# S5 state-space trunk with GLU, feed-forward layers, short convolution and modulation

A Trainium2 kernel in raw Bass, and a series of changes to it. Each change is traced through the code, then its result is given.

The kernel drives five instruction streams by hand with semaphores between engines and drains within one. The sync engine brings weight units into the two slots of `RAW`, GpSimd splits each into an F32R high part `WH` and a remainder `WL`, and the tensor engine multiplies them into PSUM banks; the scalar engine evacuates those that `up_unit` fills. A first loop over `KC` = 8 blocks builds the S5 tables in `PKA` and `KR` and stores them to `pack_dram` and `k0_dram`. A second loop reloads them and runs the chunked state scan, after which come the GLU rows, layer norms, feed-forward phases and the short convolution. Counters such as `s_up`, `s_ev`, `s_pk` and `s_wt` tell each engine when a bank or buffer has been written or read.

## The inputs

The reference program's inputs, by name, type and shape:

~~~text
x_prompt: float32 [1, 1024, 1024]
x_sample: float32 [8, 1, 1024]
c_prompt: float32 [1, 1024]
c_sample: float32 [8, 1024]
state_s5_re: float32 [1, 8, 64, 64]
state_s5_im: float32 [1, 8, 64, 64]
state_conv: float32 [1, 8, 2, 1024]
state_ffn: float32 [2, 8, 2, 5632]
w_ada: float32 [1024, 12288]
b_ada: float32 [12288]
s5_w_in: float32 [1, 1024, 1024]
s5_lam_re: float32 [1, 64, 64]
s5_lam_im: float32 [1, 64, 64]
s5_log_dt: float32 [1, 64]
s5_b_re: float32 [1, 64, 64, 16]
s5_b_im: float32 [1, 64, 64, 16]
s5_c_re: float32 [1, 64, 16, 64]
s5_c_im: float32 [1, 64, 16, 64]
s5_d: float32 [1, 1024]
s5_w_glu: float32 [1, 1024, 2048]
sc_w_in: float32 [1, 1024, 3072]
sc_conv_w: float32 [1, 3, 1024]
sc_w_out: float32 [1, 1024, 1024]
ffn_w_up: float32 [2, 1024, 5632]
ffn_conv_w: float32 [2, 3, 5632]
ffn_conv_b: float32 [2, 5632]
ffn_w_down: float32 [2, 2816, 1024]
ln_g: float32 [2, 2, 1024]
ln_b: float32 [2, 2, 1024]
~~~

## The kernel

This version passes the check below. Parts that the changes do not touch are left out, as marked.

~~~python
import math
from contextlib import ExitStack
import numpy as np
import concourse.bass as bass
from concourse import mybir
F32 = mybir.dt.float32
F32R = mybir.dt.float32r
I32 = mybir.dt.int32
ALU = mybir.AluOpType
ACT = mybir.ActivationFunctionType
D = 1024
KC = 8
SEQ = 1024
NS = 8
NT = SEQ + NS
TH = NT // 3
PT2 = SEQ - 2 * TH
DFF = 2816
FC = DFF // 128
G = 64
GC = 16
P = 64
NP_ = G // 2
L = 8
NCH = SEQ // L
ALPHA = 4.0 ** 0.25
EPS = 1e-5
U_S5, U_GLU, U_UP, U_SC = 8, 16, 4, 6
NU = U_S5 + U_GLU + 2 * (FC * 2 + FC) + 8 * 3 + 8
UP_GLU = U_S5
UP_F0 = UP_GLU + U_GLU
UP_SC = UP_F0 + 2 * FC
UP_F1 = UP_SC + 24
N_GLU = U_S5
N_F0 = N_GLU + U_GLU
N_SC = N_F0 + 3 * FC
# ... lines 37 to 40 left out
PK = 1024 + 1152 + 1024 + 256 + 256
PK_WT, PK_CA, PK_ROT, PK_BD, PK_CD = 0, 1024, 2176, 3200, 3456
KPH = 9
def bc(ap, shape):
    return ap.to_broadcast(shape)
def trunk_kernel(nc, xT, cT, wada, bada, wstream, lam, bT, cS, dT, h0T, ident, eye16, pmask, lnp,
                 cwf, cwc, stf, stc, yT, sfin, ssm, fb, fs1, cb, cs1):
    ctx = ExitStack()
    with ctx:
        def sem(name):
            return ctx.enter_context(nc.semaphore(name))
        def sb(name, shape, dt=F32, stack=ctx):
            return stack.enter_context(nc.sbuf_tensor(name, shape, dt))
        pack_dram = nc.dram_tensor("s5_pack", (KC, 128, PK), F32, kind="Internal").ap()
        k0_dram = nc.dram_tensor("s5_k0", (KC, 128, 128), F32, kind="Internal").ap()
        HH = sb("HH", [128, KC, NT], F32R)
        HL = sb("HL", [128, KC, NT], F32R)
        RAW = sb("RAW", [128, 2, 1024])
        WH = sb("WH", [128, 4, 1024], F32R)
        WL = sb("WL", [128, 4, 1024], F32R)
        MOD = sb("MOD", [128, 96, 9])
        BADA = sb("BADA", [128, 96])
        SC = sb("SC", [128, KC, 9])
        IDN = sb("IDN", [128, 128])
        ONES = sb("ONES", [128, 128])
        ZERO = sb("ZERO", [128, 1])
        LNP = sb("LNP", [128, 4, 2, KC])
        LC = sb("LC", [128, 4, KC])
        CWC = sb("CWC", [128, KC, 3])
        STC = sb("STC", [128, KC, 2, NS])
        CB = sb("CB", [128, KC, 10])
        early = ExitStack()
        UALL = sb("UALL", [128, KC, NT], F32, early)
        ADA = sb("ADA", [128, 4, 1024], F32, early)
        AP_ = sb("AP_", [128, 2, NP_, KPH], F32, early)
        RHO = sb("RHO", [128, NP_], F32, early)
        H0 = sb("H0", [128, 2, NP_, NS], F32, early)
        SSM = H0
        SFIN = sb("SFIN", [128, 2, NP_], F32, early)
        DSK = sb("DSK", [128, KC], F32, early)
        E16 = sb("E16", [128, GC], F32, early)
        PM = sb("PM", [128, 4, NS], F32, early)
        ea = ExitStack()
        PKA = sb("PKA", [128, PK], F32, ea)
        LAM = sb("LAM", [128, 3, NP_], F32, ea)
        BR = sb("BR", [128, 2, NP_, GC], F32, ea)
        CR = sb("CR", [128, 2, NP_, GC], F32, ea)
        BB = sb("BB", [128, 2, NP_, GC], F32, ea)
        AR = sb("AR", [128, 2, NP_, L], F32, ea)
        UP7 = sb("UP7", [128, 2, 7, NP_], F32, ea)
        Q = sb("Q", [128, 24, NP_], F32, ea)
        QI = sb("QI", [128, NP_], I32, ea)
        BD = sb("BD", [128, 2, 4, 2, GC], F32, ea)
        KR = sb("KR", [128, 128], F32, ea)
        TP = sb("TP", [128, 2, 4 * KPH * GC], F32, ea)
        RP = sb("RP", [128, 256], F32, ea)
        XSA, XT = UALL[:, 6, :], UALL[:, 7, :]
        RT = [Q[:, 8 * i:8 * (i + 1), :].rearrange("p a b -> p (a b)") for i in range(3)] + [RP[:, :]]
# ... lines 99 to 101 left out
        PKB = sb("PKB", [128, PK], F32, eb)
        UF = sb("UF", [128, L, NCH], F32, eb)
        UTOK = sb("UTOK", [128, 8, L, GC], F32, eb)
        UT = sb("UT", [128, 8, NCH], F32, eb)
        TQ = sb("TQ", [128, 4, 4, NCH], F32, eb)
        GS = sb("GS", [128, 2, 4, NCH + 1], F32, eb)
        TT = sb("TT", [128, 8, 128], F32, eb)
        UM = sb("UM", [128, 4, NS], F32, eb)
        SQ_ = sb("SQ_", [128, 8, 4 * NS], F32, eb)
        YT = UTOK[:, :, :, :].rearrange("p a b c -> p (a b c)").rearrange("p (s n) -> p s n", s=L)
        eb.close()
        early.close()
        X = sb("X", [128, KC, NT])
        GH = sb("GH", [128, 4, NT], F32R)
        GL = sb("GL", [128, 4, NT], F32R)
        ROWS = sb("ROWS", [128, 4, NT + 2])
        CWF = sb("CWF", [128, FC, 2, 4])
        STF = sb("STF", [128, FC * 2, 2, NS])
        FB = sb("FB", [128, FC * 2, 10])
        FSA = sb("FSA", [128, KC, NS])
        SMP = sb("SMP", [128, 2, KC, NS])
# ... lines 123 to 125 left out
        LSQ = rows_flat[:, 0:KC * TH].rearrange("p (k t) -> p k t", k=KC)
        LT = rows_flat[:, KC * TH:KC * TH + 4 * TH].rearrange("p (k t) -> p k t", k=4)
        BK = [ctx.enter_context(nc.psum_tensor(f"bank{i}", [128, 512], F32)) for i in range(8)]
# ... lines 129 to 200 left out
        N_CST = 15
        block = ctx.enter_context(nc.Block())
        @block.sync
        def _(sp):
            for dst, src in ((SC[:, :, :], cT), (BADA[:, :], bada), (IDN[:, :], ident), (LNP[:, :, :, :], lnp),
                             (LAM[:, :, :], lam), (BR[:, 0], bT[0]), (BR[:, 1], bT[1]), (CR[:, 0], cS[0]),
                             (CR[:, 1], cS[1]), (H0[:, :, :, :], h0T), (DSK[:, :], dT), (E16[:, :], eye16),
                             (PM[:, :, :], pmask), (CWC[:, :, :], cwc), (STC[:, :, :, :], stc)):
                sp.dma_start(dst, src).then_inc(s_cst, 16)
            def load_unit(n, slot):
                sp.wait_ge(s_unit, n - 1)
                sp.dma_start(RAW[:, slot, :], wstream[bass.ds(n, 1), :, :].rearrange("a p n -> p (a n)"))\
                    .then_inc(s_raw[slot], 16)
            def load_ada(blk, slot, first=False):
                if not first:
                    sp.wait_ge(s_ada, blk - 3)
                sp.dma_start(ADA[:, slot, :], wada[bass.ds(blk, 1), :, :].rearrange("a p n -> p (a n)"))\
                    .then_inc(s_adain[slot], 16)
            for b in range(4):
                load_ada(b, b, first=True)
            for n in range(2):
                sp.dma_start(RAW[:, n, :], wstream[n, :, :]).then_inc(s_raw[n], 16)
            with sp.Fori(1, 4) as g:
                for b in range(4):
                    load_ada(4 * g + b, b)
            sp.dma_start(XSA[:, :], xT[:, 0, :]).then_inc(s_xin, 16)
            with sp.Fori(1, KC) as k:
                sp.wait_ge(s_xfree, k)
                sp.dma_start(XSA[:, :], xT[:, bass.ds(k, 1), :].rearrange("p a n -> p (a n)")).then_inc(s_xin, 16)
            load_unit(2, 0)
            load_unit(3, 1)
            with sp.Fori(0, KC // 2) as a:
                for q in range(2):
                    j = 2 * a + q
                    load_unit(j + 4, q)
                    sp.wait_ge(s_kr, j + 1)
                    sp.dma_start(k0_dram[bass.ds(j, 1), :, :].rearrange("a p n -> p (a n)"), KR[:, :]).then_inc(s_krd, 16)
                    sp.wait_ge(s_wtev, 2 * (j + 1))
                    sp.wait_ge(s_bdtev, j + 1)
                    sp.wait_ge(s_rtab, j + 1)
                    sp.wait_ge(s_bd, j + 1)
                    sp.dma_start(pack_dram[bass.ds(j, 1), :, :].rearrange("a p n -> p (a n)"), PKA[:, :]).then_inc(s_pk, 16)
            sp.wait_ge(s_krd, 16 * KC)
            sp.wait_ge(s_pk, 16 * KC)
            sp.wait_ge(s_ones, 3)
            def load_pack(j, at, n, s):
                sp.dma_start(PKB[:, at:at + n],
                             pack_dram[bass.ds(j, 1), :, at:at + n].rearrange("a p n -> p (a n)")).then_inc(s, 16)
            def s5_loads(j, first):
                if not first:
                    sp.wait_ge(s_e, j)
                    sp.wait_ge(s_bu, j)
                load_pack(j, PK_WT, 1024, s_wtl)
                load_pack(j, PK_BD, 256, s_wtl)
                if not first:
                    sp.wait_ge(s_tu, j)
                kd = k0_dram[bass.ds(j, 1), :, :].rearrange("a (g c) n -> c (a g) n", c=GC)
# ... lines 258 to 278 left out
            with sp.Fori(0, 4) as a:
                for b in range(4):
                    load_ada(80 + 4 * a + b, b)
                    load_unit(12 + 4 * a + b, b % 2)
            with sp.Fori(14, NU // 2) as a:
                for b in range(2):
                    load_unit(2 * a + b, b)
            sp.wait_ge(s_y2, 3)
            sp.dma_start(yT, X[:, :, :]).then_inc(s_out, 16)
            sp.dma_start(cb, CB[:, :, :]).then_inc(s_out, 16)
            sp.dma_start(cs1, STC[:, :, 1, :]).then_inc(s_out, 16)
            sp.dma_start(fb[1], FB[:, :, :]).then_inc(s_out, 16)
            sp.dma_start(fs1[1], STF[:, :, 1, :]).then_inc(s_out, 16)
            sp.wait_ge(s_out, 16 * 7)
        @block.gpsimd
        def _(pool):
            pool.memset(ZERO[:, :], 0.0)
            pool.memset(ONES[:, :], 1.0 / D).then_inc(s_ones, 1)
            pool.drain()
            def split_unit(n, slot):
                pool.wait_ge(s_raw[slot % 2], 8 * (n - slot % 2) + 16)
                pool.tensor_tensor(WH[:, slot, :], RAW[:, slot % 2, :], bc(ZERO[:, :], [128, 1024]), ALU.add).then_inc(s_hi, 1)
                pool.wait_ge(s_hi, n + 1)
                pool.tensor_tensor(WL[:, slot, :], RAW[:, slot % 2, :], WH[:, slot, :].bitcast(F32), ALU.subtract)\
                    .then_inc(s_unit, 1)
            R = PKA[:, PK_ROT:PK_ROT + 1024].rearrange("p (a b c) -> p a b c", a=2, b=4)
            pool.memset(R[:, 0, :, 0:1], 1.0)
            pool.memset(R[:, 1, :, 0:1], 0.0)
            pool.drain()
            def rotations(j):
                for lv in range(7):
                    m = 1 << lv
                    ur, ui = (bc(UP7[:, pl, lv, bass.ds(4 * j, 4)].unsqueeze(2), [128, 4, m]) for pl in range(2))
                    t = [RT[i][:, 0:4 * m].rearrange("p (a b) -> p a b", a=4) for i in range(4)]
                    pool.tensor_tensor(t[0], R[:, 0, :, 0:m], ur, ALU.mult)
                    pool.tensor_tensor(t[1], R[:, 1, :, 0:m], ui, ALU.mult)
                    pool.tensor_tensor(t[2], R[:, 0, :, 0:m], ui, ALU.mult)
                    pool.tensor_tensor(t[3], R[:, 1, :, 0:m], ur, ALU.mult)
                    pool.drain()
                    pool.tensor_tensor(R[:, 0, :, m:2 * m], t[0], t[1], ALU.subtract)
                    last = pool.tensor_tensor(R[:, 1, :, m:2 * m], t[2], t[3], ALU.add)
                    if lv < 6:
                        pool.drain()
                last.then_inc(s_rtab, 1)
            for n in range(4):
                split_unit(n, n)
            pool.wait_ge(s_pw, 1)
            with pool.Fori(0, 2) as a:
                for q in range(4):
                    pool.wait_ge(s_pk, 64 * a + 16 * q)
                    rotations(4 * a + q)
                    pool.wait_ge(s_up, 12 * a + 3 * (q + 1))
                    split_unit(4 + 4 * a + q, q)
            pool.wait_ge(s_krd, 16 * KC)
            pool.wait_ge(s_pk, 16 * KC)
            pool.memset(TT[:, :, :], 0.0).then_inc(s_ones, 1)
            pool.memset(GS[:, :, :, 0:1], 0.0).then_inc(s_ones, 1)
            with pool.Fori(0, 3) as a:
                for b in range(4):
                    pool.wait_ge(s_up, 3 * (4 * a + b) + 3 * 9)
                    split_unit(12 + 4 * a + b, b)
            def users():
                out = [(s_up, 3 * (n + 1)) for n in range(N_F0)]
                def phase(up, dn, groups, ups):
                    seq, u, g = [], up, 0
                    def ups_(k):
                        nonlocal u
                        for _ in range(k):
                            u += 1
                            seq.append((s_up, 3 * u))
# ... lines 349 to 360 left out
            def straight(lo, hi):
                for n in range(lo, hi):
                    pool.wait_ge(*used[n - 4])
                    split_unit(n, n % 4)
            def looped(lo, count):
                with pool.Fori(0, count) as a:
                    for q in range(12):
                        s, v = used[lo + q - 4]
                        step = 24 if s is s_up else 48
                        assert used[lo + q - 4 + 12 * (count - 1)] == (s, v + step * (count - 1))
                        pool.wait_ge(s, v + step * a)
                        split_unit(lo + q + 12 * a, (lo + q) % 4)
# ... lines 373 to 378 left out
        def _(pe):
            pe.wait_ge(s_cst, 16 * N_CST)
            pe.wait_ge(s_silu, 1)
            pe.wait_ge(s_ones, 1)
            def ada_block(blk, slot, bank, col, inst):
                pe.wait_ge(s_adain[slot], 16 * inst)
                for k in range(KC):
                    m = pe.matmul(BK[bank][:, bass.ds(col, 9)], ADA[:, slot, 128 * k:128 * (k + 1)], SC[:, k, :],
                                  start=k == 0, stop=k == KC - 1)
                m.then_inc(s_ada, 1)
            def up_unit(n, slot, u, wait_bank=True, h_from=None):
                pe.wait_ge(s_unit, n + 1)
                par = slot % 2
                for t in range(3):
# ... lines 393 to 397 left out
                    for k in range(KC):
# ... lines 399 to 403 left out
                        m = pe.matmul(o, wl, hh, start=False, stop=k == KC - 1)
                    m.then_inc(s_up, 1)
            def down_pair(n, slot, d, chunks_ready, g0):
                pe.wait_ge(s_unit, n + 2)
                pe.wait_ge(s_g2, chunks_ready)
# ... lines 409 to 424 left out
            def s5_param(j):
                pe.wait_ge(s_w, j + 1)
                for pl in range(2):
                    for q in range(4):
                        m = pe.transpose(BK[6 + pl][:, 128 * q:128 * (q + 1)],
                                         W2[:, pl, q].rearrange("p s c -> p (s c)"), IDN[:, :])
                    m.then_inc(s_wt, 1)
                pe.wait_ge(s_bd, j + 1)
                pe.wait_ge(s_wtev, 2 * j + 1)
                for q in range(4):
                    for pl in range(2):
                        m = pe.matmul(BK[6][32 * q:32 * (q + 1), 0:128], BD[:, pl, q].rearrange("p a c -> p (a c)"),
                                      PKA[:, PK_CA + 576 * pl + 144 * q:PK_CA + 576 * pl + 144 * q + 128],
                                      start=pl == 0, stop=pl == 1)
                m.then_inc(s_k0, 1)
                pe.wait_ge(s_wtev, 2 * j + 2)
                for pl in range(2):
                    m = pe.transpose(BK[7][:, 128 * pl:128 * (pl + 1)], BD[:, pl].rearrange("p a b c -> p (a b c)"), IDN[:, :])
                m.then_inc(s_bdt, 1)
            pe.wait_ge(s_adaev, 1)
            pe.wait_ge(s_xfree, KC)
            for n in range(KC):
                up_unit(n, n % 4, n, wait_bank=n >= 2)
                if n:
                    pe.wait_ge(s_bdtev, n)
                    pe.wait_ge(s_kr, n)
                s5_param(n)
            def s5_inputs(j, ada):
                pe.wait_ge(s_uf, j + 1)
                if ada is not None:
                    pe.wait_ge(s_hl, ada)
                for h in range(2):
                    for q in range(4):
                        m = pe.transpose(BK[4 + h][:, 128 * q:128 * (q + 1)], UF[:, 4 * h + q, :], IDN[:, :])
                    m.then_inc(s_tok, 1)
                if ada is not None:
                    for b in range(4):
                        ada_block(None, b, 7, 9 * b, 5 + 2 * ada)
                pe.wait_ge(s_tokev, 2 * j + 2)
                for h in range(2):
                    for q in range(4):
                        m = pe.transpose(BK[4 + h][:, 128 * q:128 * (q + 1)],
                                         UTOK[:, 4 * h + q].rearrange("p s c -> p (s c)"), IDN[:, :])
                    m.then_inc(s_ut, 1)
                if ada is not None:
                    for b in range(4):
                        ada_block(None, b, 7, 36 + 9 * b, 6 + 2 * ada)
                pe.wait_ge(s_wtl, 32 * (j + 1))
                pe.wait_ge(s_utev, 2 * j + 2)
                if ada is not None:
                    pe.wait_ge(s_rot, j)
                for q in range(4):
                    for g2 in range(2):
                        for pl in range(2):
                            at = PK_WT + 512 * pl + 128 * q + 64 * g2
                            m = pe.matmul(BK[pl][64 * g2:64 * (g2 + 1), 128 * q:128 * (q + 1)], PKB[:, at:at + 64],
                                          UT[:, 2 * q + g2, :], start=q == 0, stop=True, skip_group_check=True)
                m.then_inc(s_e, 1)
            def s5_toeplitz(j):
                pe.wait_ge(s_tl, 128 * (j + 1))
                for g2 in range(2):
                    for q in range(4):
                        m = pe.matmul(BK[2 + g2][:, 128 * q:128 * (q + 1)], UT[:, 2 * q + g2, :], TT[:, 2 * q + g2, :],
                                      start=q == 0, stop=False, skip_group_check=True)
                m.then_inc(s_tu, 1)
                pe.wait_ge(s_um, j + 1)
                for pl in range(2):
                    m = pe.matmul(BK[6][:, 32 * pl:32 * (pl + 1)], PKB[:, PK_BD + 128 * pl:PK_BD + 128 * (pl + 1)],
                                  UM[:, :, :].rearrange("p a b -> p (a b)"), start=True, stop=True)
                m.then_inc(s_bu, 1)
            def s5_outputs(j):
                pe.wait_ge(s_cal, 32 * (j + 1))
                pe.wait_ge(s_g, j + 1)
                pe.wait_ge(s_adaev, j + 2)
                for pl in range(2):
                    m = pe.matmul(BK[7][:, 128:160], PKB[:, PK_CD + 128 * pl:PK_CD + 128 * (pl + 1)],
                                  SSM[:, pl, bass.ds(4 * j, 4), :].rearrange("p a b -> p (a b)"), start=pl == 0, stop=pl == 1)
                for g2 in range(2):
                    rows = slice(64 * g2, 64 * (g2 + 1))
                    for q in range(4):
                        for pl in range(2):
                            at = PK_CA + 576 * pl + 144 * q + 16
                            m = pe.matmul(BK[2 + g2][:, 128 * q:128 * (q + 1)], GS[rows, pl, q, 0:NCH],
                                          PKB[rows, at:at + 128], start=False, stop=True, skip_group_check=True)
                m.then_inc(s_y, 1)
                pe.wait_ge(s_yt, 2 * (j + 1))
                for h in range(2):
                    for q in range(4):
                        m = pe.transpose(BK[4 + h][:, 128 * q:128 * (q + 1)], YT[:, 4 * h + q, :], IDN[:, :])
                    m.then_inc(s_yb, 1)
            pe.wait_ge(s_kr, KC)
            pe.wait_ge(s_bdtev, KC)
            pe.wait_ge(s_ev, 3 * U_S5)
            s5_inputs(0, None)
            s5_toeplitz(0)
            with pe.Fori(0, KC - 1) as j:
                pe.wait_ge(s_adaev, j + 1)
                s5_inputs(j + 1, j)
                s5_outputs(j)
                s5_toeplitz(j + 1)
            pe.wait_ge(s_adaev, KC)
            pe.wait_ge(s_ysd, KC - 1)
            for h in range(2):
                for b in range(4):
                    ada_block(None, b, 7, 36 * h + 9 * b, 5 + 2 * (KC - 1) + h)
            s5_outputs(KC - 1)
            pe.wait_ge(s_hl, KC)
            with pe.Fori(0, 4) as a:
                for q in range(4):
                    n = N_GLU + 4 * a + q
# ... lines 535 to 583 left out
        def _(act):
            act.wait_ge(s_cst, 16 * N_CST)
            act.activation(SC[:, :, :], SC[:, :, :], ACT.Silu).then_inc(s_silu, 1)
            act.wait_ge(s_adaev, 1)
# ... lines 588 to 591 left out
            def take_u(n, par):
                for t in range(3):
                    act.wait_ge(s_up, 3 * n + t + 1)
                    act.activation(UALL[:, n, TH * t:TH * (t + 1)],
                                   BK[3 * par + t][:, 0:TH], ACT.Copy).then_inc(s_ev, 1)
            def take_params(j):
                if j:
                    act.wait_ge(s_pk, 16 * j)
                for pl in range(2):
                    act.wait_ge(s_wt, 2 * j + pl + 1)
                    act.activation(PKA[:, PK_WT + 512 * pl:PK_WT + 512 * (pl + 1)], BK[6 + pl][:, :], ACT.Copy)\
                        .then_inc(s_wtev, 1)
                act.wait_ge(s_bdt, j + 1)
                act.activation(PKA[:, PK_BD:PK_BD + 256], BK[7][:, 0:256], ACT.Copy).then_inc(s_bdtev, 1)
            for n in range(KC):
                take_u(n, n % 2)
                take_params(n)
            def s5_stage(j, first):
                act.activation(UF[:, :, :], UALL[:, bass.ds(j, 1), 0:SEQ].rearrange("p a (n s) -> p (a s) n", s=L),
                               ACT.Copy).then_inc(s_uf, 1)
# ... lines 612 to 621 left out
            def s5_take(j):
                act.wait_ge(s_y, j + 1)
                yv = YT.rearrange("p s (q g c) -> p g q s c", q=4, g=2)
                for g2 in range(2):
                    act.activation(yv[:, g2], BK[2 + g2][:, :].rearrange("p (q s c) -> p q s c", q=4, s=L),
                                   ACT.Gelu_apprx_tanh).then_inc(s_yt, 1)
                hv = HH[:, bass.ds(j, 1), 0:SEQ].rearrange("p a (n s) -> p (a s) n", s=L)
                act.wait_ge(s_yb, 2 * j + 2)
                act.wait_ge(s_ysd, j + 1)
                act.activation(SQ_[:, 6, 8:16], SQ_[:, 6, 0:8], ACT.Gelu_apprx_tanh).then_inc(s_ysg, 1)
                for h in range(2):
                    act.activation(hv[:, 4 * h:4 * h + 4, :], BK[4 + h][:, :].rearrange("p (s n) -> p s n", s=4), ACT.Copy)\
                        .then_inc(s_hhy, 1)
            act.wait_ge(s_ones, 3)
            s5_stage(0, True)
            with act.Fori(0, KC - 1) as j:
                s5_stage(j + 1, False)
                s5_take(j)
            s5_take(KC - 1)
            act.wait_ge(s_xl, 16)
            with act.Fori(0, KC) as n:
                act.wait_ge(s_row, n)
                for t in range(3):
                    act.wait_ge(s_up, 3 * UP_GLU + 6 * n + t + 1)
                    act.activation(T0[:, TH * t:TH * (t + 1)], BK[t][:, 0:TH], ACT.Copy).then_inc(s_ev, 1)
                for t in range(3):
                    act.wait_ge(s_up, 3 * UP_GLU + 6 * n + 3 + t + 1)
                    act.activation(T1[:, TH * t:TH * (t + 1)], BK[3 + t][:, 0:TH], ACT.Sigmoid).then_inc(s_ev, 1)
            def layer_norm(li, last):
                for t in range(3):
                    act.wait_ge(s_cent, 3 * li + t + 1)
                    if t:
                        act.wait_ge(s_var, 3 * li + t)
                    act.activation(LSQ, X[:, :, TH * t:TH * (t + 1)], ACT.Square).then_inc(s_sq, 1)
                for t in range(3):
                    act.wait_ge(s_ve, 3 * li + t + 1)
                    act.activation(LT[:, 1, :], LT[:, 0, :], ACT.Sqrt).then_inc(s_sd, 1)
                    act.wait_ge(s_xn, 3 * li + t + 1)
                    w = TH if t < 2 else PT2
                    if not last:
                        for k in range(KC):
                            act.activation(HH[:, k, TH * t:TH * t + w], X[:, k, TH * t:TH * t + w], ACT.Identity,
                                           bias=LC[:, 1, k:k + 1], scale=LC[:, 0, k:k + 1]).then_inc(s_hh, 1)
            def ffn_rows(c, u, rows_done):
                act.wait_ge(s_g2, rows_done)
                for vg in range(2):
# ... lines 668 to 670 left out
                    for t in range(3):
                        act.wait_ge(s_up, 3 * (u + vg) + t + 1)
                        b = BK[3 * vg + t]
                        act.activation(Ur[:, 2 + TH * t:2 + TH * (t + 1)], b[:, 0:TH], ACT.Copy)
                        if t == 2:
                            act.activation(FB[:, bass.ds(row, 1), :].rearrange("p a b -> p (a b)"), b[:, TH - 10:TH], ACT.Copy)
                        act.activation(Tr[:, TH * t:TH * (t + 1)], b[:, 0:TH], ACT.Identity,
                                       bias=cwr[:, bass.ds(row, 1), 3:4].rearrange("p a b -> p (a b)"),
                                       scale=cwr[:, bass.ds(row, 1), 2:3].rearrange("p a b -> p (a b)")).then_inc(s_ev, 1)
            def ffn_gelu(c_all, slot, c_gelu):
                act.wait_ge(s_conv, c_gelu)
                act.activation(T1, T1, ACT.Gelu_apprx_tanh).then_inc(s_gelu, 1)
                act.wait_ge(s_prod, c_all)
                act.activation(GH[:, slot, :], T0, ACT.Copy).then_inc(s_ghi, 1)
            def ffn(u0, c0, gel0):
                def one(slot, c):
                    ffn_rows(c, u0 + 2 * c, c0 + c)
                    ffn_gelu(c0 + c + 1, slot, gel0 + c + 1)
                for c in range(2):
                    one(c, c)
                with act.Fori(0, 5) as a:
                    for h in range(4):
                        one((2 + h) % 4, 4 * a + 2 + h)
            def short_conv(u0, c0):
                for c in range(8):
                    act.wait_ge(s_g2, c0 + c)
                    for q in range(3):
                        u = u0 + 3 * c + q
                        for t in range(3):
                            act.wait_ge(s_up, 3 * u + t + 1)
                            dst = (T1[:, TH * t:TH * (t + 1)], U0[:, 2 + TH * t:2 + TH * (t + 1)],
                                   U1[:, 2 + TH * t:2 + TH * (t + 1)])[q]
# ... lines 703 to 723 left out
        def _(dve):
            ts, tt, stt = dve.tensor_scalar, dve.tensor_tensor, dve.scalar_tensor_tensor
            fence = dve.drain
            M, A, S_ = ALU.mult, ALU.add, ALU.subtract
            def q(i):
                return Q[:, i, :]
            MAGIC = 12582912.0
            def rounded(out, x, scale, add=0.0):
                ts(out, x, scale, add, M, A)
                fence()
                ts(out, out, MAGIC, None, A)
                fence()
                ts(out, out, MAGIC, None, S_)
                fence()
            def exact_exp(out, x, n, r, p):
# ... lines 739 to 758 left out
                fence()
            def cmul(o, a, b, t, conj=False):
                tt(t[0], a[0], b[0], M)
                tt(t[1], a[1], b[1], M)
                tt(t[2], a[0], b[1], M)
                tt(t[3], a[1], b[0], M)
                fence()
                tt(o[0], t[0], t[1], S_)
                tt(o[1], t[2], t[3], A)
                fence()
            dve.wait_ge(s_cst, 16 * N_CST)
            LR, LI, LD = LAM[:, 0, :], LAM[:, 1, :], LAM[:, 2, :]
            exact_exp(q(0), LD, q(1), q(2), q(3))
# ... lines 772 to 821 left out
            for lv in range(1, 7):
                half = (UP7[:, 0, lv - 1, :], UP7[:, 1, lv - 1, :])
                cmul((UP7[:, 0, lv, :], UP7[:, 1, lv, :]), half, half, tmp4)
            ts(q(0), ap(0, 1), -1.0, None, A)
            tt(q(1), LR, LR, M)
            tt(q(2), LI, LI, M)
            fence()
            tt(q(1), q(1), q(2), A)
            tt(q(7), q(0), LR, M)
            tt(q(3), ap(1, 1), LI, M)
            tt(q(8), ap(1, 1), LR, M)
            tt(q(5), q(0), LI, M)
            fence()
            dve.reciprocal(q(1), q(1))
            tt(q(2), q(7), q(3), A)
            tt(q(4), q(8), q(5), S_)
            fence()
            tt(q(2), q(2), q(1), M)
            tt(q(4), q(4), q(1), M)
            fence()
            fr, fi = (bc(q(i).unsqueeze(2), [128, NP_, GC]) for i in (2, 4))
            t512 = [TP[:, i, 0:512].rearrange("p (a b) -> p a b", a=NP_) for i in range(2)]
            tt(t512[0], BR[:, 0], fr, M)
            tt(t512[1], BR[:, 1], fi, M)
            fence()
            tt(BB[:, 0], t512[0], t512[1], S_)
            fence()
            tt(t512[0], BR[:, 1], fr, M)
# ... lines 850 to 852 left out
            dve.memset(BD[:, :, :, :, :], 0.0)
            dve.memset(PKA[:, PK_CD:PK_CD + 256], 0.0).then_inc(s_pw, 1)
            def take_ada(wait, bank, blk0, n):
                dve.wait_ge(s_ada, wait)
                tt(MOD[:, bass.ds(blk0, n), :], BK[bank][:, 0:9 * n].rearrange("p (a b) -> p a b", a=n),
                   bc(BADA[:, bass.ds(blk0, n)].unsqueeze(2), [128, n, 9]), A).then_inc(s_adaev, 1)
            dve.wait_ge(s_ada, 16)
            tt(MOD[:, 0:16, :], BK[7][:, 0:144].rearrange("p (a b) -> p a b", a=16), bc(BADA[:, 0:16].unsqueeze(2), [128, 16, 9]), A)
            fence()
            ts(LC[:, 0, :], MOD[:, 8:16, 0], 1.0, None, A).then_inc(s_adaev, 1)
            fence()
            for k in range(KC):
                dve.wait_ge(s_xin, 16 * (k + 1))
                fence()
                ts(XT[:, 0:SEQ], XSA[:, 0:SEQ], LC[:, 0, k:k + 1], MOD[:, k, 0:1], M, A)
                stt(XT[:, SEQ:NT], MOD[:, 8 + k, 1:9], 1.0, XSA[:, SEQ:NT], A, M)
                fence()
                tt(XT[:, SEQ:NT], XT[:, SEQ:NT], MOD[:, k, 1:9], A)
                fence()
                dve.tensor_copy(HH[:, k, SEQ:NT], XT[:, SEQ:NT])
                fence()
                dve.wait_ge(s_hx, k + 1)
                tt(HL[:, k, :], XT[:, :], HH[:, k, :].bitcast(F32), S_).then_inc(s_xfree, 1)
            with dve.Fori(0, KC) as j:
                prs = bass.ds(4 * j, 4)
                av = lambda pl: bc(AR[:, pl, prs, :].unsqueeze(3), [128, 4, L, GC])
                bv = lambda pl: bc(BB[:, pl, prs, :].unsqueeze(2), [128, 4, L, GC])
                t = [TP[:, i, 0:512].rearrange("p (a b c) -> p a b c", a=4, b=L) for i in range(2)]
                fence()
                dve.wait_ge(s_wt, 2 * j)
                tt(t[0], av(0), bv(0), M)
                tt(t[1], av(1), bv(1), M)
                fence()
                tt(W2[:, 0], t[0], t[1], S_)
                fence()
                tt(t[0], av(0), bv(1), M)
                tt(t[1], av(1), bv(0), M)
                fence()
                tt(W2[:, 1], t[0], t[1], A).then_inc(s_w, 1)
                av9 = lambda pl: bc(AP_[:, pl, prs, :].unsqueeze(3), [128, 4, KPH, GC])
                cv9 = lambda pl: bc(CR[:, pl, prs, :].unsqueeze(2), [128, 4, KPH, GC])
                t = [TP[:, i, :].rearrange("p (a b c) -> p a b c", a=4, b=KPH) for i in range(2)]
                CA = [PKA[:, PK_CA + 576 * pl:PK_CA + 576 * (pl + 1)].rearrange("p (a b c) -> p a b c", a=4, b=KPH)
                      for pl in range(2)]
                fence()
                dve.wait_ge(s_pk, 16 * j)
                dve.wait_ge(s_k0, j)
                dve.wait_ge(s_bdt, j)
                tt(t[0], av9(0), cv9(0), M)
                tt(t[1], av9(1), cv9(1), M)
                fence()
                tt(CA[0], t[0], t[1], S_)
                fence()
                tt(t[0], av9(0), cv9(1), M)
                tt(t[1], av9(1), cv9(0), M)
                fence()
                tf = [TP[:, i, :] for i in range(2)]
                stt(PKA[:, PK_CA + 576:PK_CA + 1152], tf[0], -1.0, tf[1], M, S_)
                CD = PKA[:, PK_CD:PK_CD + 256].rearrange("p (x a b c) -> p x a b c", x=2, a=4, b=2)
                for g2 in range(2):
                    rows = slice(64 * g2, 64 * (g2 + 1))
                    for pl in range(2):
                        dve.tensor_copy(BD[rows, pl, :, g2, :], BB[rows, pl, prs, :])
                        last = ts(CD[rows, pl, :, g2, :], CR[rows, pl, prs, :], 1.0 - 2 * pl, None, M)
                last.then_inc(s_bd, 1)
                dve.wait_ge(s_k0, j + 1)
                dve.wait_ge(s_krd, 16 * j)
                dve.tensor_copy(KR[:, GC:128], BK[6][:, GC:128])
                stt(KR[:, 0:GC], E16[:, :], DSK[:, bass.ds(j, 1)], BK[6][:, 0:GC], M, A).then_inc(s_kr, 1)
            def masked_u(j, first):
                if not first:
                    dve.wait_ge(s_bu, j)
                tt(UM[:, :, :], PM[:, :, :], bc(UALL[:, bass.ds(j, 1), SEQ:NT], [128, 4, NS]), M).then_inc(s_um, 1)
            def s5_states(j, first):
                dve.wait_ge(s_e, j + 1)
                dve.wait_ge(s_rl, 16 * (j + 1))
                RC = PKB[:, PK_ROT:PK_ROT + 512].rearrange("p (a b) -> p a b", a=4)
                RS = PKB[:, PK_ROT + 512:PK_ROT + 1024].rearrange("p (a b) -> p a b", a=4)
                ER, EI = (BK[i][:, :].rearrange("p (a b) -> p a b", a=4) for i in range(2))
# ... lines 932 to 972 left out
            def s5_split(j):
# ... lines 974 to 990 left out
                fence()
                tt(ls, SQ_[:, 6, 8:16], hs.bitcast(F32), S_).then_inc(s_hl, 1)
            dve.wait_ge(s_ones, 3)
            masked_u(0, True)
# ... lines 995 to 1007 left out
            with dve.Fori(0, KC) as n:
# ... lines 1009 to 1016 left out
                fence()
                tt(xn[:, SEQ:NT], xn[:, SEQ:NT], T1[:, SEQ:NT], A).then_inc(s_row, 1)
            take_ada(96, 6, 80, 16)
            dve.memset(FSA[:, 0:4, :], 0.0).then_inc(s_dev, 2)
            dve.memset(FSA[:, 4:8, :], 0.0).then_inc(s_xr, 1)
            def ln_constants(li, last):
                g, b = LNP[:, li, 0, :], LNP[:, li, 1, :]
                al = 1.0 if last else ALPHA
                fence()
                ts(LC[:, 2, :], g, al, None, M)
                ts(LC[:, 3, :], b, al, None, M)
                if not last:
                    sh, sc = (MOD[:, 8 * (3 * li + 3) + 8 * i:8 * (3 * li + 3) + 8 * (i + 1), 0] for i in range(2))
                    stt(LC[:, 0, :], sc, 1.0, g, A, M)
                    stt(LC[:, 1, :], sc, 1.0, b, A, M)
                    fence()
                    tt(LC[:, 1, :], LC[:, 1, :], sh, A)
                fence()
            def layer_norm(li, last):
                ln_constants(li, last)
                for t in range(3):
                    c = slice(TH * t, TH * (t + 1))
                    dve.wait_ge(s_mean, 3 * li + t + 1)
                    tt(X[:, :, c], X[:, :, c], bc(BK[t][:, 0:TH].unsqueeze(1), [128, KC, TH]), S_).then_inc(s_cent, 1)
                for t in range(3):
                    c = slice(TH * t, TH * (t + 1))
                    dve.wait_ge(s_var, 3 * li + t + 1)
                    ts(LT[:, 0, :], BK[3 + t][:, 0:TH], EPS, None, A).then_inc(s_ve, 1)
                    dve.wait_ge(s_sd, 3 * li + t + 1)
                    dve.reciprocal(LT[:, 2, :], LT[:, 1, :])
                    fence()
                    tt(LT[:, 3, 0:TH], LT[:, 2, :], LT[:, 2, :], M)
                    fence()
                    tt(LT[:, 3, 0:TH], LT[:, 3, 0:TH], LT[:, 0, :], M)
                    fence()
                    ts(LT[:, 3, 0:TH], LT[:, 3, 0:TH], -0.5, 1.5, M, A)
                    fence()
                    tt(LT[:, 2, :], LT[:, 2, :], LT[:, 3, 0:TH], M)
                    fence()
                    tt(X[:, :, c], X[:, :, c], bc(LT[:, 2:3, :], [128, KC, TH]), M).then_inc(s_xn, 1)
                    dve.wait_ge(s_xn, 3 * li + t + 1)
                    w = TH if t < 2 else PT2
                    for k in range(KC):
                        xk = X[:, k, TH * t:TH * t + w]
                        if not last:
                            tm = LT[:, 2 + k % 2, 0:w]
                            ts(tm, xk, LC[:, 0, k:k + 1], LC[:, 1, k:k + 1], M, A)
                            fence()
                            dve.wait_ge(s_hh, KC * (3 * li + t) + k + 1)
                            tt(HL[:, k, TH * t:TH * t + w], tm, HH[:, k, TH * t:TH * t + w].bitcast(F32), S_)
                        done = ts(xk, xk, LC[:, 2, k:k + 1], LC[:, 3, k:k + 1], M, A)
                    if t == 2:
                        xs = X[:, :, SEQ:NT]
                        gb = [bc(LNP[:, li, i, :].unsqueeze(2), [128, KC, NS]) for i in range(2)]
                        tt(SMP[:, 0], xs, gb[0], M)
                        fence()
                        tt(SMP[:, 0], SMP[:, 0], gb[1], A)
                        fence()
                        if not last:
                            o = 8 * (3 * li + 3)
                            stt(SMP[:, 1], MOD[:, o + 8:o + 16, 1:9], 1.0, SMP[:, 0], A, M)
                            fence()
                            tt(SMP[:, 1], SMP[:, 1], MOD[:, o:o + 8, 1:9], A)
                            fence()
                            dve.tensor_copy(HH[:, :, SEQ:NT], SMP[:, 1])
                            fence()
                            tt(HL[:, :, SEQ:NT], SMP[:, 1], HH[:, :, SEQ:NT].bitcast(F32), S_)
                        ts(xs, SMP[:, 0], 1.0 if last else ALPHA, None, M)
                        fence()
                        dve.memset(U0[:, 0:2], 0.0)
                        done = dve.memset(U1[:, 0:2], 0.0)
                    done.then_inc(s_y2 if last else s_h, 1)
# ... lines 1089 to 1099 left out
            def end_down(gsec):
                fence()
                tt(FSA[:, :, :], FSA[:, :, :], MOD[:, gsec:gsec + 8, 1:9], M)
                fence()
                tt(X[:, :, SEQ:NT], X[:, :, SEQ:NT], FSA[:, :, :], A)
                fence()
                dve.memset(FSA[:, :, :], 0.0).then_inc(s_xr, 1)
            def hidden_split(c_all, slot):
                dve.wait_ge(s_ghi, c_all)
                tt(GL[:, slot, :], T0, GH[:, slot, :].bitcast(F32), S_).then_inc(s_g2, 1)
            def ffn_work(cc, u0, c0, gel0, slot):
                cwr = CWF[:, :, :, :].rearrange("p a b c -> p (a b) c")
                for vg in range(2):
# ... lines 1113 to 1170 left out
def _features(a):
    a = np.moveaxis(a, -1, 0)
    return np.ascontiguousarray(np.moveaxis(a.reshape((-1, 128) + a.shape[1:]), 0, 1))
def _up_units(w):
    return w.reshape(KC, 128, -1, 128).transpose(2, 1, 0, 3).reshape(-1, 128, 1024)
def _down_units(w):
    return w.reshape(-1, 128, 1024)
def _phase(ups, downs, up_n):
    groups = len(downs) // 2
    ups = ups.reshape(groups, up_n, 128, 1024)
    downs = downs.reshape(groups, 2, 128, 1024)
    parts = [ups[0]]
    for i in range(1, groups):
        parts += [ups[i], downs[i - 1]]
    return parts + [downs[-1]]
def _pairs(a):
    a = a.reshape((NP_, 2, P) + a.shape[2:])
    return np.moveaxis(a, 0, 2).reshape((128, NP_) + a.shape[3:])
def kernel(**inputs):
# ... lines 1190 to 1228 left out
    for name, a in ins.items():
        arrays[f"in_{name}"] = np.ascontiguousarray(a)
        args[name] = nc.dram_tensor(f"in_{name}", a.shape, F32, kind="ExternalInput").ap()
    for name, shape in outs.items():
        args[name] = nc.dram_tensor(f"out_{name}", shape, F32, kind="ExternalOutput").ap()
# ... lines 1234 to 1236 left out
    def tokens(a):
        return a.transpose(2, 1, 0).reshape(a.shape[2], -1)
    def groups(a):
        a = a.reshape((2, P) + a.shape[1:])
        return np.moveaxis(a, 2, 0).reshape((G, P) + a.shape[3:])
    def rows(a):
        a = a.reshape(128, FC, 2, -1)
        return a.transpose(3, 2, 1, 0).reshape(a.shape[3], 2 * DFF)
# ... lines 1245 to 1259 left out
~~~

## The check

Each version is built for the chip and then run in the instruction-level simulator with its race detector on. The run must end, and the outputs must be finite and agree with the reference within bounds. A version can fail by a data race (a PSUM bank conflict among them), a semaphore race, a deadlock, NaN or inf, wrong values, a read of memory that it has not written, or a refusal by the build. The simulator fills memory that was never written with NaN and refuses most reads of bytes that still belong to an earlier tile.

## Change 1, to the kernel above

This one passes the check and is taken as given; a later change starts from it.

~~~diff
--- before.py
+++ after.py
@@ -449,9 +449,9 @@
                     pe.wait_ge(s_bdtev, n)
                     pe.wait_ge(s_kr, n)
                 s5_param(n)
-            def s5_inputs(j, ada):
+            def s5_inputs(j, ada, first=False):
                 pe.wait_ge(s_uf, j + 1)
-                if ada is not None:
+                if ada is not None and not first:
                     pe.wait_ge(s_hl, ada)
                 for h in range(2):
                     for q in range(4):
~~~

## Change 2, to the kernel above

~~~diff
--- before.py
+++ after.py
@@ -863,7 +863,6 @@
             fence()
             for k in range(KC):
                 dve.wait_ge(s_xin, 16 * (k + 1))
-                fence()
                 ts(XT[:, 0:SEQ], XSA[:, 0:SEQ], LC[:, 0, k:k + 1], MOD[:, k, 0:1], M, A)
                 stt(XT[:, SEQ:NT], MOD[:, 8 + k, 1:9], 1.0, XSA[:, SEQ:NT], A, M)
                 fence()
@@ -878,7 +877,6 @@
                 av = lambda pl: bc(AR[:, pl, prs, :].unsqueeze(3), [128, 4, L, GC])
                 bv = lambda pl: bc(BB[:, pl, prs, :].unsqueeze(2), [128, 4, L, GC])
                 t = [TP[:, i, 0:512].rearrange("p (a b c) -> p a b c", a=4, b=L) for i in range(2)]
-                fence()
                 dve.wait_ge(s_wt, 2 * j)
                 tt(t[0], av(0), bv(0), M)
                 tt(t[1], av(1), bv(1), M)
~~~

The change removes two vector-engine fences, one at the top of the `XT` loop over `k` and one before the wait on `s_wt` in the `W2` loop. Two things are to be checked: whether the wait on `s_xin` orders each rewrite of `XT` after the earlier accesses to it, and whether each iteration's first writes to `TP` come after the previous iteration's last reads of it.

At trip `k` the vector engine waits for `s_xin` at 16·(k+1). For `k` ≥ 1 that transfer is issued behind `sp.wait_ge(s_xfree, k)`, and the k-th `s_xfree` increment sits on the previous trip's `tt(HL[:, k, :], XT[:, :], ...)`. That subtraction is the trip's last vector instruction, and a fence stands between it and the trip's other printed accesses to `XT`. A met `s_xin` therefore shows the old row consumed before `ts(XT[:, 0:SEQ], ...)` rewrites it. On trip 0, `MOD` and `LC` already have fences behind their writes.

In the `W2` loop the last read of `TP` is `stt(PKA[:, PK_CA + 576:PK_CA + 1152], tf[0], -1.0, tf[1], M, S_)`. Eight vector instructions on `BD` and `CD` follow, and the eighth posts `s_bd`; the Trainium skill's page "PSUM — Partial Sum Buffer" states that this queue is a strict FIFO. The tensor engine passes `pe.wait_ge(s_bd, j + 1)` before it posts `s_k0`, and the vector engine passes `dve.wait_ge(s_k0, j + 1)` before the next trip writes `TP`. On trip 0 the fences of the `XT` loop lie behind the earlier `t512` uses.

Verdict: it passes the check.

Result: the version passed the check.

## Change 3, to the kernel above

~~~diff
--- before.py
+++ after.py
@@ -292,20 +292,23 @@
             sp.wait_ge(s_out, 16 * 7)
         @block.gpsimd
         def _(pool):
-            pool.memset(ZERO[:, :], 0.0)
             pool.memset(ONES[:, :], 1.0 / D).then_inc(s_ones, 1)
-            pool.drain()
+            pool.wait_ge(s_cst, 16 * N_CST)
+            def apart():
+                pool.wait_ge(s_cst, 16 * N_CST)
             def split_unit(n, slot):
                 pool.wait_ge(s_raw[slot % 2], 8 * (n - slot % 2) + 16)
-                pool.tensor_tensor(WH[:, slot, :], RAW[:, slot % 2, :], bc(ZERO[:, :], [128, 1024]), ALU.add).then_inc(s_hi, 1)
+                apart()
+                pool.tensor_copy(WH[:, slot, :], RAW[:, slot % 2, :]).then_inc(s_hi, 1)
                 pool.wait_ge(s_hi, n + 1)
                 pool.tensor_tensor(WL[:, slot, :], RAW[:, slot % 2, :], WH[:, slot, :].bitcast(F32), ALU.subtract)\
                     .then_inc(s_unit, 1)
-            R = PKA[:, PK_ROT:PK_ROT + 1024].rearrange("p (a b c) -> p a b c", a=2, b=4)
-            pool.memset(R[:, 0, :, 0:1], 1.0)
-            pool.memset(R[:, 1, :, 0:1], 0.0)
-            pool.drain()
             def rotations(j):
+                apart()
+                R = PKA[:, PK_ROT:PK_ROT + 1024].rearrange("p (a b c) -> p a b c", a=2, b=4)
+                pool.memset(R[:, 0, :, 0:1], 1.0)
+                pool.memset(R[:, 1, :, 0:1], 0.0)
+                pool.drain()
                 for lv in range(7):
                     m = 1 << lv
                     ur, ui = (bc(UP7[:, pl, lv, bass.ds(4 * j, 4)].unsqueeze(2), [128, 4, m]) for pl in range(2))
~~~

The change drops the memset of `ZERO`, makes `split_unit` fill `WH` by `tensor_copy`, moves the seeding of `R` into `rotations`, and adds waits on `s_cst`. Two things are to be checked: whether `WH` receives the same F32R value with no reader of `ZERO` remaining, and whether each seeding of `R` falls after the previous pack transfer from `PKA` and before the products that read it.

The sync engine issues 15 constant transfers of 16 before any wait, so `s_cst` reaches 240 = 16·`N_CST`. The `s_ones` increment precedes the new wait, and every later `apart()` finds it met. The old add wrote x + 0.0 into the F32R tile `WH`; `tensor_copy` writes the same x into the same tile. The operand `bc(ZERO[:, :], [128, 1024])` leaves with the add, and no other printed line reads `ZERO`, so its missing memset exposes no unwritten column there. `pool.wait_ge(s_hi, n + 1)` still precedes the subtraction, which reads `WH` back, so `WH` and `WL` still sum to `RAW`.

The loop waits for `s_pk` at 64·a + 16·q, which is 16·j, before `rotations(4 * a + q)`. By then j pack transfers have finished reading `PKA`, and each was issued behind `sp.wait_ge(s_rtab, j + 1)`, so the previous rotation is complete too. The memsets touch only `PK_ROT` columns 2176 to 3199, which no printed scalar or vector write covers. `pool.drain()` separates them from the first products. Every level writes columns m to 2m−1 with m ≥ 1, so the seeds 1 and 0 survive all seven levels.

Verdict: it passes the check.

Result: the version passed the check.

## Change 4, on top of change 1

~~~diff
--- before.py
+++ after.py
@@ -305,7 +305,9 @@
             pool.memset(R[:, 0, :, 0:1], 1.0)
             pool.memset(R[:, 1, :, 0:1], 0.0)
             pool.drain()
-            def rotations(j):
+            def rotations(j, first):
+                if not first:
+                    pool.wait_ge(s_pk, 16 * j)
                 for lv in range(7):
                     m = 1 << lv
                     ur, ui = (bc(UP7[:, pl, lv, bass.ds(4 * j, 4)].unsqueeze(2), [128, 4, m]) for pl in range(2))
@@ -323,12 +325,13 @@
             for n in range(4):
                 split_unit(n, n)
             pool.wait_ge(s_pw, 1)
-            with pool.Fori(0, 2) as a:
-                for q in range(4):
-                    pool.wait_ge(s_pk, 64 * a + 16 * q)
-                    rotations(4 * a + q)
-                    pool.wait_ge(s_up, 12 * a + 3 * (q + 1))
-                    split_unit(4 + 4 * a + q, q)
+            rotations(0, True)
+            pool.wait_ge(s_up, 3)
+            split_unit(4, 0)
+            for j in range(1, KC):
+                rotations(j, False)
+                pool.wait_ge(s_up, 3 * (j + 1))
+                split_unit(4 + j, j % 4)
             pool.wait_ge(s_krd, 16 * KC)
             pool.wait_ge(s_pk, 16 * KC)
             pool.memset(TT[:, :, :], 0.0).then_inc(s_ones, 1)
@@ -517,11 +520,14 @@
             pe.wait_ge(s_ev, 3 * U_S5)
             s5_inputs(0, None)
             s5_toeplitz(0)
-            with pe.Fori(0, KC - 1) as j:
+            def scan_step(j, first):
                 pe.wait_ge(s_adaev, j + 1)
-                s5_inputs(j + 1, j)
+                s5_inputs(j + 1, j, first)
                 s5_outputs(j)
                 s5_toeplitz(j + 1)
+            scan_step(0, True)
+            with pe.Fori(1, KC - 1) as j:
+                scan_step(j, False)
             pe.wait_ge(s_adaev, KC)
             pe.wait_ge(s_ysd, KC - 1)
             for h in range(2):
@@ -639,8 +645,9 @@
                 s5_take(j)
             s5_take(KC - 1)
             act.wait_ge(s_xl, 16)
-            with act.Fori(0, KC) as n:
-                act.wait_ge(s_row, n)
+            def glu_rows(n, first):
+                if not first:
+                    act.wait_ge(s_row, n)
                 for t in range(3):
                     act.wait_ge(s_up, 3 * UP_GLU + 6 * n + t + 1)
                     act.activation(T0[:, TH * t:TH * (t + 1)], BK[t][:, 0:TH], ACT.Copy).then_inc(s_ev, 1)
@@ -873,13 +880,14 @@
                 fence()
                 dve.wait_ge(s_hx, k + 1)
                 tt(HL[:, k, :], XT[:, :], HH[:, k, :].bitcast(F32), S_).then_inc(s_xfree, 1)
-            with dve.Fori(0, KC) as j:
+            def s5_params(j, first):
                 prs = bass.ds(4 * j, 4)
                 av = lambda pl: bc(AR[:, pl, prs, :].unsqueeze(3), [128, 4, L, GC])
                 bv = lambda pl: bc(BB[:, pl, prs, :].unsqueeze(2), [128, 4, L, GC])
                 t = [TP[:, i, 0:512].rearrange("p (a b c) -> p a b c", a=4, b=L) for i in range(2)]
                 fence()
-                dve.wait_ge(s_wt, 2 * j)
+                if not first:
+                    dve.wait_ge(s_wt, 2 * j)
                 tt(t[0], av(0), bv(0), M)
                 tt(t[1], av(1), bv(1), M)
                 fence()
@@ -895,9 +903,10 @@
                 CA = [PKA[:, PK_CA + 576 * pl:PK_CA + 576 * (pl + 1)].rearrange("p (a b c) -> p a b c", a=4, b=KPH)
                       for pl in range(2)]
                 fence()
-                dve.wait_ge(s_pk, 16 * j)
-                dve.wait_ge(s_k0, j)
-                dve.wait_ge(s_bdt, j)
+                if not first:
+                    dve.wait_ge(s_pk, 16 * j)
+                    dve.wait_ge(s_k0, j)
+                    dve.wait_ge(s_bdt, j)
                 tt(t[0], av9(0), cv9(0), M)
                 tt(t[1], av9(1), cv9(1), M)
                 fence()
@@ -916,9 +925,13 @@
                         last = ts(CD[rows, pl, :, g2, :], CR[rows, pl, prs, :], 1.0 - 2 * pl, None, M)
                 last.then_inc(s_bd, 1)
                 dve.wait_ge(s_k0, j + 1)
-                dve.wait_ge(s_krd, 16 * j)
+                if not first:
+                    dve.wait_ge(s_krd, 16 * j)
                 dve.tensor_copy(KR[:, GC:128], BK[6][:, GC:128])
                 stt(KR[:, 0:GC], E16[:, :], DSK[:, bass.ds(j, 1)], BK[6][:, 0:GC], M, A).then_inc(s_kr, 1)
+            s5_params(0, True)
+            with dve.Fori(1, KC) as j:
+                s5_params(j, False)
             def masked_u(j, first):
                 if not first:
                     dve.wait_ge(s_bu, j)
~~~

The change unrolls the `rotations` loop, peels first iterations into `scan_step` and `s5_params`, turns the scalar engine's GLU loop body into `glu_rows`, and skips some waits when `first` is true. Two things are to be checked: whether every wait skipped for `first` has a threshold already met, and whether the scalar engine still evacuates all `KC` GLU rows into `T0` and `T1` with their `s_ev` increments.

At index 0 the skipped thresholds are 16·0 for `s_pk` and `s_krd`, 2·0 for `s_wt`, and 0 for `s_hl`, `s_row`, `s_k0` and `s_bdt`. Semaphores count up from 0, so each was met anyway.

In the version it starts from, `act.Fori(0, KC)` issued six evacuations per row, 48 `s_ev` increments. Now that body is `def glu_rows(n, first):`, directly followed by `def layer_norm(li, last):`. The name is new and the diff adds no call of it, so `s_ev` stays at the 24 of `take_u`.

The S5 loop turns `wait_bank` off only for its first two units. GLU units 8 and 9 fill `BK[0]` to `BK[5]`; unit 10 needs unit 8's banks, whose evacuation would raise `s_ev` above 24. The tensor engine halts with `s_up` at 30. GpSimd needs 33 to split unit 14, and `load_unit`, which needs `s_unit` at n − 1, stops behind it. The vector engine's GLU row needs `T1`, announced by the same `s_ev`. The scalar engine's `layer_norm` needs `s_cent`, posted by the vector engine after those rows. Nobody can advance.

Verdict: it deadlocks.

Result: the version deadlocked.

~~~text
DeadlockException: Deadlock detected!
simulate(): machine quiescent with 42 timeline(s) still parked — deadlock:
  core 0 I-11726: parked on SemWait { wait: SyncWait { sync_type: semaphore, id: 116, ant_name: Some("up_bank_taken"), wait_mode: sem_ge_reg, wait_value: None, wait_reg: Some("DVE_tmp_11723") }, receive_overhead_ns: 7 }
  core 0 I-11727: parked on DeviceAcquire { device: Engine { engine: DVE, component: WAIT_STAGE }, role: OTHER, parts: DeviceParts { mask: 65535, mode: 0 } }
  core 0 I-14077: parked on SemWait { wait: SyncWait { sync_type: semaphore, id: 114, ant_name: Some("unit_split"), wait_mode: sem_ge_reg, wait_value: None, wait_reg: Some("SP_tmp_378") }, receive_overhead_ns: 0 }
[cut]
~~~

## Change 5, on top of change 2

~~~diff
--- before.py
+++ after.py
@@ -227,12 +227,10 @@
             with sp.Fori(1, KC) as k:
                 sp.wait_ge(s_xfree, k)
                 sp.dma_start(XSA[:, :], xT[:, bass.ds(k, 1), :].rearrange("p a n -> p (a n)")).then_inc(s_xin, 16)
-            load_unit(2, 0)
-            load_unit(3, 1)
             with sp.Fori(0, KC // 2) as a:
                 for q in range(2):
                     j = 2 * a + q
-                    load_unit(j + 4, q)
+                    load_unit(j + 2, q)
                     sp.wait_ge(s_kr, j + 1)
                     sp.dma_start(k0_dram[bass.ds(j, 1), :, :].rearrange("a p n -> p (a n)"), KR[:, :]).then_inc(s_krd, 16)
                     sp.wait_ge(s_wtev, 2 * (j + 1))
@@ -240,6 +238,8 @@
                     sp.wait_ge(s_rtab, j + 1)
                     sp.wait_ge(s_bd, j + 1)
                     sp.dma_start(pack_dram[bass.ds(j, 1), :, :].rearrange("a p n -> p (a n)"), PKA[:, :]).then_inc(s_pk, 16)
+            for n in (10, 11):
+                load_unit(n, n % 2)
             sp.wait_ge(s_krd, 16 * KC)
             sp.wait_ge(s_pk, 16 * KC)
             sp.wait_ge(s_ones, 3)
@@ -827,14 +827,14 @@
             tt(q(2), LI, LI, M)
             fence()
             tt(q(1), q(1), q(2), A)
-            tt(q(7), q(0), LR, M)
+            tt(q(2), q(0), LR, M)
             tt(q(3), ap(1, 1), LI, M)
-            tt(q(8), ap(1, 1), LR, M)
+            tt(q(4), ap(1, 1), LR, M)
             tt(q(5), q(0), LI, M)
             fence()
             dve.reciprocal(q(1), q(1))
-            tt(q(2), q(7), q(3), A)
-            tt(q(4), q(8), q(5), S_)
+            tt(q(2), q(2), q(3), A)
+            tt(q(4), q(4), q(5), S_)
             fence()
             tt(q(2), q(2), q(1), M)
             tt(q(4), q(4), q(1), M)
@@ -892,7 +892,6 @@
                 t = [TP[:, i, :].rearrange("p (a b c) -> p a b c", a=4, b=KPH) for i in range(2)]
                 CA = [PKA[:, PK_CA + 576 * pl:PK_CA + 576 * (pl + 1)].rearrange("p (a b c) -> p a b c", a=4, b=KPH)
                       for pl in range(2)]
-                fence()
                 dve.wait_ge(s_pk, 16 * j)
                 dve.wait_ge(s_k0, j)
                 dve.wait_ge(s_bdt, j)
@@ -1020,7 +1019,6 @@
             def ln_constants(li, last):
                 g, b = LNP[:, li, 0, :], LNP[:, li, 1, :]
                 al = 1.0 if last else ALPHA
-                fence()
                 ts(LC[:, 2, :], g, al, None, M)
                 ts(LC[:, 3, :], b, al, None, M)
                 if not last:
~~~

The change issues unit loads two places later around the pack loop, reuses `q(2)` and `q(4)` in place of `q(7)` and `q(8)`, and removes two fences. Two things are to be checked: whether each unit that `split_unit` awaits is loaded before the sync engine waits on work following that split, and whether `TP` is rewritten for `CA` only after the `W2[:, 1]` sum has read it.

GpSimd splits units 0 to 3 before any rotation, and `split_unit(3, 3)` waits for `s_raw[1]` at 8·(3−1)+16 = 32, the load of unit 3. That load is now issued at trip `j` = 1, behind trip 0's `sp.wait_ge(s_rtab, j + 1)`. The first `s_rtab` increment comes from `rotations(0)`, behind that split. Load, rotation and split wait on one another in a circle.

`tt(W2[:, 1], t[0], t[1], A)` reads `TP`, and `tt(t[0], av9(0), cv9(0), M)` rewrites it. At `j` = 0 the waits between them have threshold 0, so with the fence gone nothing orders the two.

Both faults are met after a third. `tt(q(1), q(1), q(2), A)` reads `q(2)`, and the next vector instruction is now `tt(q(2), q(0), LR, M)`, with no fence before it. The Trainium skill's page "VectorE: DVE Perf Modes" calls the flush after an op a start-to-start gap, not a data-visibility fence. These lines precede the `W2` loop, and the circle shows only once every engine has stopped, so the race on `Q` comes first.

Verdict: it fails with a data race.

Result: the version failed with a data race.

~~~text
RaceCondition: Single-core race (core 0)
WRITE(Q) without proper synchronization with prior op READ(Q) which is DVE instruction #189, but this WRITE is only synchronized with DVE instructions through #188.
Prior Instruction I-11176 : DVE TensorTensor out=[dt.float32@Q_set+32:[[768, 128], [1, 32]]] in=[dt.float32@Q_set+32:[[768, 128], [1, 32]], dt.float32@Q_set+64:[[768, 128], [1, 32]]] op=AluOpType.add 
Current Instruction I-11177 : DVE TensorTensor out=[dt.float32@Q_set+64:[[768, 128], [1, 32]]] in=[dt.float32@Q_set:[[768, 128], [1, 32]], dt.float32@LAM_set:[[96, 128], [1, 32]]] op=AluOpType.mult 
~~~
